# Two-pass beta/decay projection with stacked hi/lo weights and a folding matmul, and S5 tap products spread over both column halves of the PE array

A Trainium2 kernel in raw Bass, reviewed for correctness before it was run.

## The reference

~~~python
import math
import jax, jax.numpy as jnp
from jax import lax
import numpy as np
D_MODEL = 1024
BATCH = 1
SEQ = 512
DEPTH = 2
N_EVEN = (DEPTH + 1) // 2
N_ODD = DEPTH // 2
GDN_HEAD_DIM = 128
GDN_WIDTH = D_MODEL // 2
GDN_HEADS = GDN_WIDTH // GDN_HEAD_DIM
CONV_K = 4
CHUNK = 64
S5_WIDTH = D_MODEL - GDN_WIDTH
S5_GROUP = 16
S5_GROUPS = S5_WIDTH // S5_GROUP
S5_STATE = 64
SB_HEAD_DIM = 128
SB_HEADS = D_MODEL // SB_HEAD_DIM
QBLOCK = 128
FFN_HIDDEN = -(-8 * D_MODEL // (3 * 256)) * 256
EVEN_IN = 4 * GDN_WIDTH + 2 * GDN_HEADS + S5_WIDTH
NORM_EPS = 1e-6
kernel_name = "hybrid_gdn_s5_stickbreak_adaln"
def rms_norm(x, w):
    xf = x.astype(jnp.float32)
    y = xf * lax.rsqrt(jnp.mean(xf * xf, axis=-1, keepdims=True) + NORM_EPS)
    return y.astype(x.dtype) * w
def l2_normalize(x):
    return x * lax.rsqrt(jnp.sum(x * x, axis=-1, keepdims=True) + NORM_EPS)
def causal_depthwise_conv(x, w):
    k_len, ch = w.shape
    return lax.conv_general_dilated(x, w[:, None, :].astype(x.dtype), window_strides=(1,),
                                    padding=[(k_len - 1, 0)],
                                    dimension_numbers=('NWC', 'WIO', 'NWC'),
                                    feature_group_count=ch)
def gated_delta_rule_chunked(q, k, v, g, beta):
    bsz, seq, nh, dk = q.shape
    dv = v.shape[-1]
    n = seq // CHUNK
    def to_chunks(t):
        return t.reshape(bsz, n, CHUNK, nh, -1).transpose(0, 3, 1, 2, 4)
    q, k, v = to_chunks(q), to_chunks(k), to_chunks(v)
    g = to_chunks(g[..., None])[..., 0]
    beta = to_chunks(beta[..., None])[..., 0]
    gc = jnp.cumsum(g, axis=-1)
    idx = jnp.arange(CHUNK)
    incl = idx[:, None] >= idx[None, :]
    strict = idx[:, None] > idx[None, :]
    decay = jnp.exp(jnp.where(incl, gc[..., :, None] - gc[..., None, :], -jnp.inf))
    k_beta = k * beta[..., None]
    lower = jnp.where(strict, jnp.einsum('bhnid,bhnjd->bhnij', k_beta, k) * decay, 0.0)
    lhs = lower + jnp.eye(CHUNK, dtype=lower.dtype)
    rhs = jnp.concatenate([v * beta[..., None], k_beta * jnp.exp(gc)[..., None]], axis=-1)
    sol = lax.linalg.triangular_solve(lhs, rhs, left_side=True, lower=True, unit_diagonal=True)
    u, w = sol[..., :dv], sol[..., dv:]
    attn = jnp.einsum('bhnid,bhnjd->bhnij', q, k) * decay
    q_dec = q * jnp.exp(gc)[..., None]
    g_last = gc[..., -1:]
    k_dec = k * jnp.exp(g_last - gc)[..., None]
    state_decay = jnp.exp(g_last[..., 0])
    xs = tuple(jnp.moveaxis(t, 2, 0) for t in (q_dec, k_dec, u, w, attn, state_decay))
    def step(state, inp):
        qd, kd, ui, wi, ai, sd = inp
        v_new = ui - jnp.einsum('bhck,bhkv->bhcv', wi, state)
        o = jnp.einsum('bhck,bhkv->bhcv', qd, state) + jnp.einsum('bhcs,bhsv->bhcv', ai, v_new)
        state = state * sd[..., None, None] + jnp.einsum('bhck,bhcv->bhkv', kd, v_new)
        return state, o
    s0 = jnp.zeros((bsz, nh, dk, dv), jnp.float32)
    _, o = lax.scan(step, s0, xs)
    return o.transpose(1, 0, 3, 2, 4).reshape(bsz, seq, nh, dv)
def s5_layer(u, lam_re, lam_im, log_dt, b_re, b_im, c_re, c_im, d_skip, glu_w, glu_b):
    f32 = jnp.float32
    bsz, seq, _ = u.shape
    uf = u.astype(f32).reshape(bsz, seq, S5_GROUPS, S5_GROUP)
    lr, li = lam_re.astype(f32), lam_im.astype(f32)
    dt = jnp.exp(log_dt.astype(f32))[:, None]
    mag = jnp.exp(lr * dt)
    lb_re, lb_im = mag * jnp.cos(li * dt), mag * jnp.sin(li * dt)
    den = lr * lr + li * li
    num_re, num_im = lb_re - 1.0, lb_im
    f_re = (num_re * lr + num_im * li) / den
    f_im = (num_im * lr - num_re * li) / den
    br, bi = b_re.astype(f32), b_im.astype(f32)
    bb_re = f_re[..., None] * br - f_im[..., None] * bi
    bb_im = f_re[..., None] * bi + f_im[..., None] * br
    bu_re = jnp.einsum('blgh,gph->lbgp', uf, bb_re)
    bu_im = jnp.einsum('blgh,gph->lbgp', uf, bb_im)
    a_re = jnp.broadcast_to(lb_re, (seq, 1, S5_GROUPS, S5_STATE))
    a_im = jnp.broadcast_to(lb_im, (seq, 1, S5_GROUPS, S5_STATE))
    def combine(e1, e2):
        a1r, a1i, b1r, b1i = e1
        a2r, a2i, b2r, b2i = e2
        return (a1r * a2r - a1i * a2i, a1r * a2i + a1i * a2r,
                a2r * b1r - a2i * b1i + b2r, a2r * b1i + a2i * b1r + b2i)
    _, _, xr, xi = lax.associative_scan(combine, (a_re, a_im, bu_re, bu_im), axis=0)
    y = (jnp.einsum('lbgp,ghp->blgh', xr, c_re.astype(f32))
         - jnp.einsum('lbgp,ghp->blgh', xi, c_im.astype(f32))
         + d_skip.astype(f32).reshape(S5_GROUPS, S5_GROUP) * uf)
    y = jax.nn.gelu(y.reshape(bsz, seq, S5_WIDTH))
    y = y * jax.nn.sigmoid(y @ glu_w.astype(f32) + glu_b.astype(f32))
    return y.astype(u.dtype)
def even_mixer(h, w_in, conv_w, a_log, dt_bias, head_norm_w, lam_re, lam_im, log_dt,
               b_re, b_im, c_re, c_im, d_skip, glu_w, glu_b, w_out):
    bsz, seq, _ = h.shape
    W, H = GDN_WIDTH, GDN_HEADS
    proj = h @ w_in
    qkv = jax.nn.silu(causal_depthwise_conv(proj[..., :3 * W], conv_w))
    z = proj[..., 3 * W:4 * W]
    b_lin = proj[..., 4 * W:4 * W + H]
    a_lin = proj[..., 4 * W + H:4 * W + 2 * H]
    u = proj[..., 4 * W + 2 * H:]
    f32 = jnp.float32
    q, k, v = (t.astype(f32).reshape(bsz, seq, H, GDN_HEAD_DIM) for t in jnp.split(qkv, 3, axis=-1))
    q = l2_normalize(q) * (GDN_HEAD_DIM ** -0.5)
    k = l2_normalize(k)
    beta = jax.nn.sigmoid(b_lin.astype(f32))
    g = -jnp.exp(a_log.astype(f32)) * jax.nn.softplus(a_lin.astype(f32) + dt_bias.astype(f32))
    o = gated_delta_rule_chunked(q, k, v, g, beta)
    o = rms_norm(o, head_norm_w.astype(f32)) * jax.nn.silu(z.astype(f32).reshape(bsz, seq, H, GDN_HEAD_DIM))
    o = o.reshape(bsz, seq, W).astype(h.dtype)
    y_s5 = s5_layer(u, lam_re, lam_im, log_dt, b_re, b_im, c_re, c_im, d_skip, glu_w, glu_b)
    return jnp.concatenate([o, y_s5], axis=-1) @ w_out
def stick_breaking_attention(q, k, v):
    bsz, seq, nh, d = q.shape
    nb = seq // QBLOCK
    f32 = jnp.float32
    scale = d ** -0.5
    qb = q.astype(f32).reshape(bsz, nb, QBLOCK, nh, d).transpose(1, 0, 3, 2, 4)
    kh = k.astype(f32).transpose(0, 2, 1, 3)
    vh = v.astype(f32).transpose(0, 2, 1, 3)
    key_pos = jnp.arange(seq)
    def block(args):
        qi, bi = args
        q_pos = bi * QBLOCK + jnp.arange(QBLOCK)
        z = jnp.einsum('bhqd,bhkd->bhqk', qi, kh) * scale
        valid = key_pos[None, :] < q_pos[:, None]
        log_1m = jnp.where(valid, jax.nn.log_sigmoid(-z), 0.0)
        between = lax.cumsum(log_1m, axis=3, reverse=True) - log_1m
        wts = jnp.where(valid, jnp.exp(jax.nn.log_sigmoid(z) + between), 0.0)
        return jnp.einsum('bhqk,bhkd->bhqd', wts, vh)
    o = lax.map(block, (qb, jnp.arange(nb)))
    return o.transpose(1, 0, 3, 2, 4).reshape(bsz, seq, nh, d).astype(q.dtype)
def odd_mixer(h, w_in, w_out):
    bsz, seq, _ = h.shape
    q, k, v = (t.reshape(bsz, seq, SB_HEADS, SB_HEAD_DIM) for t in jnp.split(h @ w_in, 3, axis=-1))
    o = stick_breaking_attention(q, k, v)
    return o.reshape(bsz, seq, D_MODEL) @ w_out
def swiglu(h, w_in, w_out):
    gate, up = jnp.split(h @ w_in, 2, axis=-1)
    return (jax.nn.silu(gate) * up) @ w_out
def setup_inputs(seed: int = 0) -> dict:
    key = jax.random.key(seed)
    ks = iter(jax.random.split(key, 32))
    f32 = jnp.float32
    D, F = D_MODEL, FFN_HIDDEN
    G, P, Hs = S5_GROUPS, S5_STATE, S5_GROUP
    def nrm(shape, scale):
        return scale * jax.random.normal(next(ks), shape, f32)
    def unif(shape, lo, hi):
        return jax.random.uniform(next(ks), shape, f32, lo, hi)
    x = nrm((BATCH, SEQ, D), 1.0)
    c = nrm((BATCH, D), 1.0)
    ada_w = nrm((DEPTH, D, 6 * D), D ** -0.5)
    ada_b = nrm((DEPTH, 6 * D), 0.02)
    norm_mix_w = 1.0 + nrm((DEPTH, D), 0.02)
    norm_ffn_w = 1.0 + nrm((DEPTH, D), 0.02)
    ffn_w_in = nrm((DEPTH, D, 2 * F), D ** -0.5)
    ffn_w_out = nrm((DEPTH, F, D), F ** -0.5)
    hy_w_in = nrm((N_EVEN, D, EVEN_IN), D ** -0.5)
    hy_conv_w = nrm((N_EVEN, CONV_K, 3 * GDN_WIDTH), CONV_K ** -0.5)
    hy_a_log = jnp.log(unif((N_EVEN, GDN_HEADS), 1.0, 16.0))
    dt = jnp.exp(unif((N_EVEN, GDN_HEADS), math.log(1e-3), math.log(1e-1)))
    hy_dt_bias = dt + jnp.log(-jnp.expm1(-dt))
    hy_head_norm_w = 1.0 + nrm((N_EVEN, GDN_HEAD_DIM), 0.02)
    s5_lam_re = -0.5 + nrm((N_EVEN, G, P), 0.01)
    s5_lam_im = jnp.pi * jnp.arange(P, dtype=f32) + nrm((N_EVEN, G, P), 0.01)
    s5_log_dt = unif((N_EVEN, G), math.log(1e-3), math.log(1e-1))
    s5_b_re = nrm((N_EVEN, G, P, Hs), (2 * Hs) ** -0.5)
    s5_b_im = nrm((N_EVEN, G, P, Hs), (2 * Hs) ** -0.5)
    s5_c_re = nrm((N_EVEN, G, Hs, P), 0.5)
    s5_c_im = nrm((N_EVEN, G, Hs, P), 0.5)
    s5_d = nrm((N_EVEN, S5_WIDTH), 1.0)
    s5_glu_w = nrm((N_EVEN, S5_WIDTH, S5_WIDTH), S5_WIDTH ** -0.5)
    s5_glu_b = nrm((N_EVEN, S5_WIDTH), 0.02)
    hy_w_out = nrm((N_EVEN, D, D), D ** -0.5)
    sb_w_in = nrm((N_ODD, D, 3 * D), D ** -0.5)
    sb_w_out = nrm((N_ODD, D, D), D ** -0.5)
    final_norm_w = 1.0 + nrm((D,), 0.02)
    return {"x": x, "c": c, "ada_w": ada_w, "ada_b": ada_b,
            "norm_mix_w": norm_mix_w, "norm_ffn_w": norm_ffn_w,
            "ffn_w_in": ffn_w_in, "ffn_w_out": ffn_w_out,
            "hy_w_in": hy_w_in, "hy_conv_w": hy_conv_w, "hy_a_log": hy_a_log,
            "hy_dt_bias": hy_dt_bias, "hy_head_norm_w": hy_head_norm_w,
            "s5_lam_re": s5_lam_re, "s5_lam_im": s5_lam_im, "s5_log_dt": s5_log_dt,
            "s5_b_re": s5_b_re, "s5_b_im": s5_b_im, "s5_c_re": s5_c_re, "s5_c_im": s5_c_im,
            "s5_d": s5_d, "s5_glu_w": s5_glu_w, "s5_glu_b": s5_glu_b, "hy_w_out": hy_w_out,
            "sb_w_in": sb_w_in, "sb_w_out": sb_w_out, "final_norm_w": final_norm_w}
def reference(x, c, ada_w, ada_b, norm_mix_w, norm_ffn_w, ffn_w_in, ffn_w_out,
              hy_w_in, hy_conv_w, hy_a_log, hy_dt_bias, hy_head_norm_w,
              s5_lam_re, s5_lam_im, s5_log_dt, s5_b_re, s5_b_im, s5_c_re, s5_c_im,
              s5_d, s5_glu_w, s5_glu_b, hy_w_out, sb_w_in, sb_w_out, final_norm_w):
    h = x
    c_act = jax.nn.silu(c)
    for i in range(DEPTH):
        mod = (c_act @ ada_w[i] + ada_b[i])[:, None, :]
        sh_m, sc_m, gt_m, sh_f, sc_f, gt_f = jnp.split(mod, 6, axis=-1)
        hn = rms_norm(h, norm_mix_w[i]) * (1.0 + sc_m) + sh_m
        j = i // 2
        if i % 2 == 0:
            y = even_mixer(hn, hy_w_in[j], hy_conv_w[j], hy_a_log[j], hy_dt_bias[j], hy_head_norm_w[j],
                           s5_lam_re[j], s5_lam_im[j], s5_log_dt[j], s5_b_re[j], s5_b_im[j],
                           s5_c_re[j], s5_c_im[j], s5_d[j], s5_glu_w[j], s5_glu_b[j], hy_w_out[j])
        else:
            y = odd_mixer(hn, sb_w_in[j], sb_w_out[j])
        h = h + gt_m * y
        hn = rms_norm(h, norm_ffn_w[i]) * (1.0 + sc_f) + sh_f
        h = h + gt_f * swiglu(hn, ffn_w_in[i], ffn_w_out[i])
    return rms_norm(h, final_norm_w)
_drawn_inputs = setup_inputs
def setup_inputs(seed=0):
    import zlib
    import numpy as np
    out = dict(_drawn_inputs(seed))
    spreads = {}
    factors = {'norm_mix_w': 3.751,
     'norm_ffn_w': 3.116,
     'hy_head_norm_w': 8.0,
     's5_lam_re': 200.0,
     's5_glu_b': 64.0,
     'final_norm_w': 21.541,
     's5_lam_im': 24.28,
     's5_log_dt': 25.72,
     's5_b_re': 32.944,
     's5_b_im': 32.752,
     's5_c_re': 32.592,
     's5_c_im': 32.576}
    for name, (base, spread) in spreads.items():
        noise = np.random.default_rng([zlib.crc32(name.encode()), seed]).standard_normal(out[name].shape)
        drawn = base * np.exp(spread * noise) if base else spread * noise
        out[name] = __import__('jax').numpy.asarray(drawn.astype(out[name].dtype))
    for name, factor in factors.items():
        out[name] = (out[name] * factor).astype(out[name].dtype)
    return out
~~~

## The kernel before

This version passed the check below.

Parts that the change does not touch are left out, as marked.

~~~python
from contextlib import ExitStack
import numpy as np
import concourse.bass as bass
from concourse import mybir
F32 = mybir.dt.float32
F32R = mybir.dt.float32r
I32 = mybir.dt.int32
ALU = mybir.AluOpType
ACT = mybir.ActivationFunctionType
AX = mybir.AxisListType
P = 128
T = 512
D = 1024
KT = D // P
TT = T // P
F = 2816
W = 512
NH = 4
EPS = 1e-6
KB = 1024
G, GH, GP = 32, 16, 64
PAIRS = G // 2
SC = 8
NC = T // SC
HALVES = (12, 10)
FT = sum(HALVES)
B_U, B_QKV, B_Z, B_GLU, B_OUT0, B_FF0 = 0, 4, 16, 20, 24, 32
FF_UNITS = 2 * (HALVES[0] + HALVES[1]) + 2 * 16
B_SB = B_FF0 + FF_UNITS
B_OUT1 = B_SB + 24
B_FF1 = B_OUT1 + 10
GDN_STAGES = [("gr",), ("kt", "vt"), ("lt",), ("at",), ("y",), ("l",),
# ... lines 33 to 35 left out
GDN_AT = {}
# ... lines 37 to 40 left out
RING_USES = [sum(1 for q in GDN_AT.values() if q % 4 == b) for b in range(4)]
TWO_PI = 2 * np.pi
# ... lines 43 to 45 left out
PI_BELOW = float(np.nextafter(np.float32(np.pi), np.float32(0)))
LN2_1, LN2_2 = 0.693359375, -2.12194440e-4
ROUND = 12582912.0
Z_OFF = (0, T, 2 * T, T + 384)
Z_BANK, Z_COL = tuple(o // T for o in Z_OFF), tuple(o % T for o in Z_OFF)
def trunk(nc, x, c, ada_w, ada_b, norm_mix_w, norm_ffn_w, ffn_w_in, ffn_w_out, hy_w_in, hy_conv_w,
# ... lines 52 to 55 left out
    with ctx:
# ... lines 57 to 62 left out
        wlo = [at(f"wlo{s}", 48 + 8 * s, [P, 2048], F32R) for s in range(2)]
        hn_hi = at("hn_hi", 64, [P, KT, T], F32R)
        hn_lo = at("hn_lo", 80, [P, KT, T], F32R)
        gs_hi, gs_lo = at("gs_hi", 116, [P, KT, T], F32R), at("gs_lo", 162, [P, KT, T], F32R)
        ff_hi = at("ff_hi", 96, [P, 12, T], F32R)
        ff_lo = at("ff_lo", 120, [P, 12, T], F32R)
        ada1_in = [at(f"ada1_in{s}", 144 + 12 * s, [P, 3072]) for s in range(2)]
        ada1_acc = at("ada1_acc", 168, [P, 3072])
        qk_fold = at("qk_fold", 177.625, [P, 64])
        norm_fold = at("norm_fold", 180.5, [P, KT + 1, 16])
        x_tok = at("x_tok", 64, [P, TT, D])
        x_sq = at("x_sq", 154, [P, TT, D])
        x_n = at("x_n", 120, [P, KT, T])
        lam_raw = at("lam_raw", 182, [16, 4, P])
        ada_first = [at(f"ada_first{g}", o, [P, 4, D]) for g, o in enumerate((48, 96, 138, 80))]
        w_in = [at(f"w_in{n}", o, [P, PAIRS // 2, P]) for n, o in enumerate((104, 108, 138, 142))]
        b_re, b_im = (at(n, 112 + i, [P, PAIRS, GH]) for i, n in enumerate(("b_re", "b_im")))
        c_re, nc_re, nc_im = (at(n, 114 + i, [P, PAIRS, GH])
                              for i, n in enumerate(("c_re", "nc_re", "nc_im")))
        bb_re, bb_im = (at(n, 117 + i, [P, PAIRS, GH]) for i, n in enumerate(("bb_re", "bb_im")))
        w_ba = at("w_ba", 119, [P, KT, 8])
        w_ba_hi, w_ba_lo = at("w_ba_hi", 119.25, [P, KT, 8], F32R), at("w_ba_lo", 119.5, [P, KT, 8], F32R)
        u_perm = at("u_perm", 96, [P, 4, SC, NC])
        v_re = at("v_re", 120, [P, PAIRS, SC + 1, GH])
        v_im = at("v_im", 129, [P, PAIRS, SC + 1, GH])
        m_in = at("m_in", 138, [P, G, P])
        u_rows = at("u_rows", 154, [P, G, NC])
        m_pair, u_pair = (t[:, :, :].rearrange("p (i two) m -> p i two m", two=2) for t in (m_in, u_rows))
        wt_re = at("wt_re", 178, [P, PAIRS, SC, GH])
        wt_im = at("wt_im", 162, [P, PAIRS, SC, GH])
        s_re, s_im = at("s_re", 162, [P, PAIRS, NC]), at("s_im", 166, [P, PAIRS, NC])
        c_raw = at("c_raw", 170, [P, 2, 4, P])
        v_t = at("v_t", 186, [P, 6, SC + 1, GH])
        wt_t = at("wt_t", 186, [P, 1024])
        scan_a, scan_b = at("scan_a", 170, [P, 49 * PAIRS]), at("scan_b", 173.125, [P, 49 * PAIRS])
        pw_re, pw_im = (at(n, 176.25 + 0.5625 * i, [P, SC + 1, PAIRS])
                        for i, n in enumerate(("pw_re", "pw_im")))
# ... lines 100 to 118 left out
        XT, Z = diagonal("XT", 108), diagonal("Z", 136)
# ... lines 120 to 136 left out
        def small(name, shape, dt=F32):
            t = at(name, cursor[0], shape, dt)
            cursor[0] += -(-int(np.prod(shape[1:])) // 8) * 8 * 4 / KB
            return t
        ident, ones, triu, tril, below = (small(n, [P, P])
                                          for n in ("ident", "ones", "triu", "tril", "below"))
        bd_lower = small("bd_lower", [P, P])
        level = [small(f"level{i}", [P, P]) for i in range(3)]
        tmp = [small(f"tmp{i}", [P, T]) for i in range(2)]
        S = at("S", 194.5, [P, NH, P])
        sq = small("sq", [P, T])
        skip = at("skip", 194.5, [GH, G, GH])
        sq_sum = small("sq_sum", [P, T])
        diag = small("diag", [P, TT, P])
        vec_a, vec_b = at("vec_a", 174.0, [96, P]), at("vec_b", 174.5, [93, P])
        ba_row = at("ba_row", 136, [8, T])
        vb = small("vb", [P, 93])
        ada_bias = small("ada_bias", [P, 96])
        mod = small("mod", [P, 96])
        c_col, c_act = small("c_col", [P, 8]), small("c_act", [P, 8])
        n_scale = small("n_scale", [P, KT])
        cst = small("cst", [P, 2])
        shift_bias = small("shift_bias", [P, 2])
        ss, rstd = small("ss", [P, TT]), small("rstd", [P, TT])
        ba = small("ba", [P, TT, 8])
        beta, g_log, gc, gc_exp, k_fac, s_fac = (small(n, [P, TT, NH]) for n in (
            "beta", "g_log", "gc", "gc_exp", "k_fac", "s_fac"))
        g_t = [at(f"g_t{i}", 177.5 + 0.0625 * i, [P, TT, NH]) for i in range(2)]
        neg_a, dt_b = small("neg_a", [P, NH]), small("dt_b", [P, NH])
        k_root, k_gain, k_minus, q_eps = (small(n, [P, NH, TT]) for n in (
            "k_root", "k_gain", "k_minus", "q_eps"))
        o_ss, o_rn = small("o_ss", [P, NH, TT]), small("o_rn", [P, NH, TT])
        bd_upper = small("bd_upper", [P, P])
        fold_sum, mod_fold = small("fold_sum", [P, 32]), small("mod_fold", [P, 96])
        lam = at("lam", 184, [P, 12, PAIRS])
        q_pw = at("q_pw", 200.5, [P, 2, SC, PAIRS])
        g_tq = at("g_tq", 176.0, [P, 4, PAIRS])
        bb_t = at("bb_t", 175.0, [P, PAIRS, GH])
        both_re, both_im = at("both_re", 112, [P, PAIRS, 48]), at("both_im", 115, [P, PAIRS, 48])
        strict_lower, strict_upper, eye = (m_[:, 0:64] for m_ in (bd_lower, bd_upper, level[2]))
        sq_two = [sq, sq_b]
        shift_t = at("shift_t", 144, [P, KT, 256])
        tmp_o = [sq, diag[:, :, :].rearrange("p c i -> p (c i)")]
        assert base + cursor[0] * KB <= nc.sbuf_usable_end, cursor
        root_row = diag[:, :, :].rearrange("p c i -> p (c i)")
        shift_acc = root_row[:, 0:2 * P]
        scaled_hi, scaled_lo = (None, gs_hi, hn_hi, hn_hi), (None, gs_lo, hn_lo, hn_lo)
        EPS_C, ONE_C = cst[:, 0:1], cst[:, 1:2]
        TAP_BANKS, W_BANKS = (1, 7, 4, 5), (5, 7, 4)
        RAW_71_READ = 7
        PROJECT_BANKS = (7, 5, 0, 1, 2, 3)
        CONV, NMIX, NFFN, NFIN, GLUB, HNW = 0, 48, 64, 80, 88, 92
        banks = ctx.enter_context(nc.psum_tensor("banks", [P, 8, T], F32))
        bank = [banks[:, i, :] for i in range(8)]
        flat = banks[:, :, :].rearrange("p b t -> p (b t)")
        u_dram = nc.dram_tensor("u_rows_dram", [SC, W, NC], F32, kind="Internal").ap()
        y_dram = nc.dram_tensor("y_rows_dram", [SC, W, NC], F32, kind="Internal").ap()
        def sem(name):
            return ctx.enter_context(nc.semaphore(name))
# ... lines 196 to 206 left out
        first_ld = [sem(f"ada_first{g}_loaded") for g in range(8)]
        ba_rows, ba_copied = sem("ba_rows_summed"), sem("ba_rows_and_decay_rates")
        ada1_ld = [sem(f"ada1_loaded{s}") for s in range(2)]
        gate_ld = [sem(f"ada_gate{s}_loaded") for s in range(2)]
# ... lines 211 to 232 left out
        ys_hi_done, ys_done, glu_mul, mix_s5 = (sem(n) for n in (
            "ys_hi_ready", "ys_ready", "glu_product_ready", "s5_half_ready"))
        ba_in, ba_split, ba_sum = (sem(n) for n in (
            "w_ba_loaded", "w_ba_split", "ba_summed"))
        g_done, gc_sum, gc_diff, gates = (sem(n) for n in (
# ... lines 238 to 295 left out
        def _(sp):
            def load_slot(n, s, views, first=False):
                if not first:
                    sp.wait_ge(lo_done, n - 1)
# ... lines 300 to 319 left out
            for g in range(8):
                rows = ada_w[0].rearrange("(p t) n -> p t n", t=8)[:, 2 * (g % 4):2 * (g % 4) + 2, :]
                sp.dma_start(ada_first[g // 2][:, 2 * (g % 2):2 * (g % 2) + 2, :],
                             rows[:, :, (g // 4) * D:(g // 4 + 1) * D]).then_inc(first_ld[g], 16)
                if g == 3:
                    load_slot(0, 0, cols(w, U0)(0), first=True)
# ... lines 326 to 332 left out
            for part, src in enumerate((s5_c_re, s5_c_im)):
                rows = src[0].rearrange("(q g) h p -> (g h) q p", q=4)
                for two in range(2):
                    sp.dma_start(c_raw[:, part, :, 64 * two:64 * two + 64], rows).then_inc(c_raw_in, 16)
            for s in range(2):
                load_slot(2 + s, s, cols(w, 256 * s)(s))
# ... lines 339 to 347 left out
            for j in range(SC):
                sp.dma_start(u_rows[j * GH:(j + 1) * GH, :, :],
                             u_dram[j].rearrange("(g h) c -> h g c", h=GH)).then_inc(u_in, 16)
            for n in range(5, 8):
                load_slot(n, n % 2, cols(w, 256 * (n - 2))(n % 2))
# ... lines 353 to 361 left out
            for j in range(1, SC):
                sp.dma_start(m_in[j * GH:(j + 1) * GH, :, j * GH:P],
                             m_in[0:GH, :, 0:P - j * GH]).then_inc(m_done, 16)
            for t in range(2, 8):
                ada0_tile(3, t)
# ... lines 367 to 370 left out
            for i in range(SC):
# ... lines 372 to 374 left out
                sp.dma_start(y_dram[i].rearrange("(g h) c -> h g c", h=GH),
                             u_rows[i * GH:(i + 1) * GH, :, :]).then_inc(y_out, 16)
            sp.wait_ge(y_out, 128)
            for t in range(4):
# ... lines 379 to 433 left out
        def _(pe):
            def pass3(o, lh, ll, rh, rl, first, last):
                pe.matmul(o, lh, rh, start=first, stop=False)
                pe.matmul(o, lh, rl, start=False, stop=False)
# ... lines 438 to 450 left out
            def slot_ready(n):
                pe.wait_ge(lo_done, n + 1)
            def four_blocks(slot, unit, rhs_hi, rhs_lo, k_tiles=KT, first=False):
                for s in range(2):
                    slot_ready(slot + s)
# ... lines 456 to 509 left out
            def first_pair(slot, unit, n, pair, sums_at=2, rows_at=3):
# ... lines 511 to 514 left out
                for k in range(KT):
                    pe.wait_ge(sc_done, 8 * (n - 1) + k + 1)
                    for two in range(2):
                        last = pass3(bank[pair[two]][:, :], mh[:, k, two, :], ml[:, k, two, :],
                                     scaled_hi[n][:, k, :], scaled_lo[n][:, k, :], k == 0, k == KT - 1)
                        if k == KT - 1:
# ... lines 521 to 537 left out
            for n in range(3):
                last = pe.transpose(bank[5][:, 16 * n:16 * n + 16], lam_raw[:, n, :], ident[0:16, 0:16])
            last.then_inc(lam_t, 1)
            def mod_rows(part, t):
                pe.wait_ge(first_ld[4 * part + t // 2], 16)
                for half in range(2):
                    rows = slice(64 * part + 32 * half, 64 * part + 32 * half + 32)
                    last = pe.matmul(bank[4][rows, :], c_act[:, t:t + 1].to_broadcast([P, 32]),
                                     ada_first[2 * part + t // 4][:, t % 4, half * T:half * T + T],
                                     start=t == 0, stop=t == 7)
                if t == 7:
                    last.then_inc((shift_sum, rows_sum)[part], 1)
            def turned(k, src, done):
                for t in range(TT):
                    last = pe.transpose(bank[k % 4][:, t * P:(t + 1) * P], src[:, t, k * P:(k + 1) * P], ident[:, :])
                last.then_inc(done, 1)
            pe.wait_ge(x_in, 16 * TT)
# ... lines 555 to 559 left out
            pe.wait_ge(vec_in, 16 * 7)
            pe.transpose(bank[7][:, 96:192], vec_a[:, :], ident[0:96, 0:96])
            pe.transpose(bank[7][:, 192:285], vec_b[:, :], ident[0:93, 0:93]).then_inc(vec_t, 1)
            for k in range(4, KT):
                pe.wait_ge(x_done, k - 3)
# ... lines 565 to 574 left out
                    mod_rows(0, 4)
                    mod_rows(0, 5)
            mod_rows(0, 6)
            mod_rows(0, 7)
            for t in range(KT):
                mod_rows(1, t)
            pe.wait_ge(rows_copied, 1)
            for k in range(TT):
                last = pe.transpose(bank[6][:, k * P:(k + 1) * P], sq[:, k * P:(k + 1) * P], ident[:, :])
            last.then_inc(mod_sum, 1)
            pe.wait_ge(xn_done, KT)
            as_tiles_come(0, B_U, 0, (0, 1), halves)
            pe.wait_ge(lam_exp, 1)
            pe.wait_ge(ba_split, 2)
            for k in range(KT):
                last = pass3(bank[5][0:8, :], w_ba_hi[:, k, :], w_ba_lo[:, k, :], hn_hi[:, k, :],
                             hn_lo[:, k, :], k == 0, k == KT - 1)
            last.then_inc(ba_rows, 1)
            slot_ready(1)
            for j in range(2):
                gemm(2 + j, 1, j, hn_hi, hn_lo)
            pe.wait_ge(c_raw_in, 16 * 4)
            for part, b in enumerate((4, 6)):
                for q in range(4):
                    last = pe.transpose(bank[b][:, q * P:(q + 1) * P], c_raw[:, part, q, :], ident[:, :])
            last.then_inc(c_t, 1)
            def ba_turned():
                pe.wait_ge(c_done, 1)
                for t in range(TT):
                    last = pe.transpose(bank[6][:, 300 + 8 * t:308 + 8 * t], ba_row[:, t * P:(t + 1) * P],
                                        ident[0:8, 0:8])
                last.then_inc(ba_sum, 1)
            def after_second():
                w_turned(3, 3)
                ba_turned()
            def w_turned(first, n):
                pe.wait_ge(wt_done, 2)
                pe.wait_ge(ba_copied, 1)
                for q in range(first, first + n):
                    src = (wt_re, wt_im)[q // 4]
                    if q == 2:
                        pe.wait_ge(c_done, 1)
                    if q >= 3:
                        pe.wait_ge(w_done, q - 2)
                    for r in range(4):
                        i = 4 * (q % 4) + r
                        last = pe.transpose(bank[W_BANKS[q % 3]][:, r * P:(r + 1) * P],
                                            src[:, i, :, :].rearrange("p j h -> p (j h)"), ident[:, :])
                    last.then_inc(wt_t_done, 1)
            def blocks_then(slot, unit, then):
                for s in range(2):
                    slot_ready(slot + s)
                    for j in range(2):
                        r = 2 * s + j
                        pe.wait_ge(block_free, unit + r - 3)
                        gemm(r, s, j, hn_hi, hn_lo)
                        if r in then:
                            then[r]()
# ... lines 633 to 636 left out
            for part in range(2):
                for hb in range(2):
                    b = 4 + 2 * part + hb
                    for r in range(8):
                        for par in range(2):
                            i = 8 * hb + r
                            last = pe.matmul(bank[b][64 * par:64 * par + 64, r * NC:(r + 1) * NC],
                                             w_in[2 * part + hb][:, r, 64 * par:64 * par + 64],
                                             u_rows[:, 2 * i + par, :], start=True, stop=True)
                    last.then_inc(p_sum, 1)
            def squares_summed(w_):
                pe.wait_ge(qk_sum, NH * w_ + NH)
                for q in range(4):
                    last = pe.matmul(bank[6 - w_][32 * q:32 * q + 32, 0:16], fold_sum[:, :],
                                     qk_fold[:, :].rearrange("p (k q) -> p q k", q=4)[:, q, :],
                                     start=True, stop=True)
                last.then_inc(qk_cols, 1)
            def taps():
                pe.wait_ge(bb_done, 1)
                pe.wait_ge(v_done, 1)
                pe.wait_ge(g_abs, 1)
                pe.wait_ge(both_done, 1)
                pe.wait_ge(p_done, 4)
                pe.wait_ge(block_free, B_QKV + 6)
                for r in range(4):
                    for q, b in enumerate(TAP_BANKS):
                        pe.matmul(bank[b][0:48, r * P:(r + 1) * P], both_re[:, 4 * q + r, :],
                                  v_re[:, 4 * q + r, 0:SC, :], start=True, stop=False)
                    for q, b in enumerate(TAP_BANKS):
                        last = pe.matmul(bank[b][0:48, r * P:(r + 1) * P], both_im[:, 4 * q + r, :],
                                         v_im[:, 4 * q + r, 0:SC, :], start=False, stop=True)
                        if r == 3:
                            last.then_inc(k_sum, 1)
            def gate_sums():
                pe.wait_ge(k_done, 4)
                pe.wait_ge(g_done, 1)
                gl = g_log[:, :, :].rearrange("p c h -> p (c h)")
                pe.matmul(bank[7][:, 340:356], triu[:, :], gl, start=True, stop=True)
                pe.matmul(bank[7][:, 356:372], ones[:, :], gl, start=True, stop=True).then_inc(gc_sum, 1)
            blocks_then(4, B_QKV + 4, {})
            taps()
            blocks_then(6, B_QKV + 8, {0: lambda: pe.wait_ge(k_done, 2), 1: lambda: squares_summed(0),
                                       3: gate_sums})
            blocks_then(8, B_Z, {2: lambda: squares_summed(1)})
            def product(name, hd, f, n=TT):
# ... lines 682 to 687 left out
            def turn(name, hd, src):
                product(name, hd, lambda o, c_: pe.transpose(o, src[:, hd, c_, :], ident[:, :]))
            def mul(name, hd, l, r):
                product(name, hd, lambda o, c_: pe.matmul(o, l[:, hd, c_, :], r[:, hd, c_, :],
                                                          start=True, stop=True))
            def pair(name, hd, l, r):
# ... lines 694 to 696 left out
                for c_ in range(TT):
                    for t in (0, 64):
                        last = pe.matmul(bank[b][t:t + 64, 64 * c_:64 * c_ + 64], l(slice(t, t + 64), hd, c_),
                                         r(slice(t, t + 64), hd, c_), start=True, stop=True)
                last.then_inc(gdn_done, 1)
            def block_of(m_):
                return lambda rows, hd, c_: m_[rows, hd, c_, :]
            def lt_block(rows, hd, c_):
                return LT[rows, hd, c_, rows]
            def eye_block(rows, hd, c_):
                return eye[rows, :]
            def mul_pair(name, hd, l, r):
                pair(name, hd, block_of(l), block_of(r))
# ... lines 710 to 727 left out
            def lanes(r):
                for n, (_, b, _) in enumerate(slots):
                    i, par = 8 * (n // 2) + r, n % 2
                    yield bank[b][:, r * NC:], slice(64 * par, 64 * par + 64), i, 2 * i + par
            for r in range(8):
                wide = 2 if r < 7 else 1
                for o, rows, i, g in lanes(r):
                    pe.matmul(o[:, 0:wide * NC], m_in[:, g, :],
                              u_rows[:, g:g + wide, :].rearrange("p a c -> p (a c)"), start=True, stop=False)
                for o, rows, i, g in lanes(r):
                    pe.matmul(o[:, 0:wide * NC].rearrange("p (a c) -> p a c", c=NC)[:, :, 1:NC],
                              v_re[rows, i, 1:SC + 1, :], s_re[rows, i:i + wide, 0:NC - 1],
# ... lines 740 to 1084 left out
        def _(act):
# ... lines 1086 to 1123 left out
            def c_parts():
                act.wait_ge(c_t, 1)
                for par in range(2):
                    rows = slice(64 * par, 64 * par + 64)
                    for dst, b, scale in ((c_re, 4, 1.0), (nc_re, 4, -1.0), (nc_im, 6, -1.0)):
                        src = bank[b].rearrange("p (i two h) -> p i two h", two=2, h=GH)[rows, :, par, :]
                        last = act.activation(dst[rows, :, :], src, ACT.Copy, scale=scale)
                last.then_inc(c_done, 1)
            for t in range(TT):
# ... lines 1133 to 1144 left out
            act.activation(lam[:, 11, :], lam[:, 8, :], ACT.Sin)
            act.activation(lam[:, 10, :], lam[:, 7, :], ACT.Sin).then_inc(lam_trig, 1)
            act.wait_ge(factors, 1)
            for t in range(TT):
                act.activation(x_sq[:, t, :], x_tok[:, t, :], ACT.Copy, scale=rstd[:, t:t + 1]).then_inc(xn_tok, 1)
            for k in range(4, KT):
                x_copied(k)
            for k in range(KT):
                act.wait_ge(xn_t, k + 1)
                act.activation(x_n[:, k, :], bank[k % 4], ACT.Copy).then_inc(xn_done, 1)
            act.wait_ge(raw_in[0], 32)
            act.activation(whi[0][:, :], raw[0][:, :], ACT.Copy).then_inc(hi_done, 1)
            act.wait_ge(rows_sum, 1)
            act.activation(sq[:, :], bank[4][:, :], ACT.Copy).then_inc(rows_copied, 1)
            act.wait_ge(ba_in, 16)
            act.activation(w_ba_hi[:, :, :], w_ba[:, :, :], ACT.Copy).then_inc(ba_split, 1)
            def hi(n, s, width=2048, first=False):
                act.wait_ge(raw_in[s], raw_value(n))
                if not first:
                    act.wait_ge(block_done, 2 * (n - 1))
                act.activation(whi[s][:, 0:width], raw[s][:, 0:width], ACT.Copy).then_inc(hi_done, 1)
            def hi_at(n0, i, per, s, width=2048):
                act.wait_ge(raw_in[s], 32 * (n0 // 2 + 1) + 16 * per * i)
                act.wait_ge(block_done, 2 * (n0 - 1) + 2 * per * i)
                act.activation(whi[s][:, 0:width], raw[s][:, 0:width], ACT.Copy).then_inc(hi_done, 1)
            def raw_value(n):
                return 32 * (n // 2 + 1)
            def norm_hi(n, shift, k):
                act.wait_ge(h_scaled, 8 * n + k + 1)
                act.activation(hn_hi[:, k, :], tmp[k % 2][:, :], ACT.Identity,
                               bias=mod[:, shift + k:shift + k + 1]).then_inc(hi_norm, 1)
            def late_norm(n, shift, slot, unit):
# ... lines 1177 to 1187 left out
                        act.wait_ge(block_done, unit + 2)
                    norm_hi(n, shift, k)
                    if k == 4:
                        hi(slot + 2, slot % 2)
            def square(value, n, m, i=None):
                at_ = m if i is None else m + 4 * i
                act.wait_ge(block_free, value)
                act.wait_ge(sq_added, 8 * n + at_)
                act.activation(sq[:, :], h[:, at_, :], ACT.Square).then_inc(sq_done, 1)
            act.wait_ge(vec_ready, 2)
            for k in range(KT):
                act.activation(hn_hi[:, k, :], x_n[:, k, :], ACT.Identity, bias=mod[:, k:k + 1],
                               scale=n_scale[:, k:k + 1]).then_inc(hi_norm, 1)
            hi(1, 1, first=True)
            act.wait_ge(ba_rows, 1)
            act.activation(ba_row[:, :], bank[5][0:8, :], ACT.Copy).then_inc(ba_copied, 1)
            act.wait_ge(gdn_in, 32)
            act.activation(neg_a[:, :], neg_a[:, :], ACT.Exp).then_inc(ba_copied, 1)
            for r in range(4):
                act.wait_ge(block_done, B_U + r + 1)
                act.activation(u_perm[:, r, :, :], perm(bank[r]), ACT.Copy).then_inc(block_free, 1)
                if r % 2:
                    hi(2 + r // 2, r // 2)
            c_parts()
            act.preload_act_table(ACT.Silu)
            def squares(n):
                hd, w_ = n % NH, n // NH
                act.wait_ge(silu_done, n + 1)
                if n >= 2:
                    act.wait_ge(qk_sum, n - 1)
                act.activation(tmp_o[hd % 2][:, :], conv[:, w_, hd, :], ACT.Square).then_inc(qk_sq, 1)
# ... lines 1219 to 1255 left out
                    act.wait_ge(wt_t_done, q + 1)
                    act.activation(w_in[q // 2][:, 4 * (q % 2):4 * (q % 2) + 4, :],
                                   bank[W_BANKS[q % 3]].rearrange("p (i m) -> p i m", i=4), ACT.Copy)\
                       .then_inc(w_done, 1)
            qkv(0)
            for q in range(4):
                act.wait_ge(p_sum, q + 1)
                dst = (s_re, s_im)[q // 2]
                act.activation(dst[:, 8 * (q % 2):8 * (q % 2) + 8, :],
                               bank[4 + q].rearrange("p (i c) -> p i c", c=NC), ACT.Copy).then_inc(p_done, 1)
            qkv(1)
            act.wait_ge(m_zero, 1)
            for q, b in enumerate(TAP_BANKS):
                act.wait_ge(k_sum, q + 1)
                for par in range(2):
                    rows = slice(32 * par, 32 * par + GH)
                    act.activation(m_pair[0:GH, 4 * q:4 * q + 4, par, :],
                                   bank[b][rows, :].rearrange("p (g m) -> p g m", g=4), ACT.Copy).then_inc(k_done, 1)
            first_tap(2, 0)
            act.wait_ge(g_abs, 1)
            step(act.activation(g_t[0][:, :, :], g_t[0][:, :, :], ACT.Exp, scale=-1.0))
            act.activation(g_t[0][:, :, :], g_t[0][:, :, :], ACT.Ln, bias=ONE_C).then_inc(g_ln, 1)
            act.activation(beta[:, :, :], ba[:, :, 0:NH], ACT.Sigmoid).then_inc(g_ln, 1)
            act.preload_act_table(ACT.Silu)
            qkv(2)
            act.wait_ge(gc_diff, 1)
            act.activation(gc_exp[:, :, :], gc[:, :, :], ACT.Exp)
            act.activation(k_fac[:, :, :], k_fac[:, :, :], ACT.Exp)
            act.activation(s_fac[:, :, :], s_fac[:, :, :], ACT.Exp).then_inc(gates, 1)
            act.wait_ge(qk_cols, 4)
            act.activation(k_root[:, :, :], k_root[:, :, :], ACT.Sqrt).then_inc(k_root_done, 1)
# ... lines 1287 to 1365 left out
            def ffn(layer, slot, unit, n):
                act.preload_act_table(ACT.Silu)
                hidden = FT * layer
                for half, n_f in enumerate(HALVES):
                    def hidden_tiles(i, first=False):
                        for s in range(2):
                            m = hidden + 2 * i + s
# ... lines 1373 to 1524 left out
        def _(dve):
# ... lines 1526 to 1530 left out
            TTO, TS, STT = dve.tensor_tensor, dve.tensor_scalar, dve.scalar_tensor_tensor
            MUL, ADD, SUB, MAX, MIN = ALU.mult, ALU.add, ALU.subtract, ALU.max, ALU.min
# ... lines 1533 to 1631 left out
            def root_spread(n):
                dve.wait_ge(sd_done, root_value(n))
                step(dve.reciprocal(rstd[:, :], rstd[:, :]))
                for c_ in range(TT):
                    TS(diag[:, c_, :], ident[:, :], rstd[:, c_:c_ + 1], None, MUL).then_inc(factors, 1)
            def normed(n, k):
                dve.wait_ge(factors, scale_value(n))
# ... lines 1639 to 1642 left out
            def normed_lo(n, shift, k):
                dve.wait_ge(hi_norm, 8 * n + k + 1)
                STT(hn_lo[:, k, :], tmp[k % 2][:, :], mod[:, shift + k:shift + k + 1],
                    hn_hi[:, k, :].bitcast(F32), ADD, SUB).then_inc(hn_done, 1)
            def sums_cleared():
                dve.memset(sq_sum[:, :], 0.0).then_inc(sq_added, 1)
# ... lines 1649 to 1694 left out
            def w_rows(part, half):
                a_, b_, dst, op = ((pr, pi, wt_re, SUB), (pi, pr, wt_im, ADD))[part]
                ii = slice(8 * half, 8 * half + 8)
                def b4(x_):
                    return x_[:, ii, :].unsqueeze(2).to_broadcast([P, 8, SC, GH])
                def p4(x_):
                    return x_[:, ii, :].unsqueeze(3).to_broadcast([P, 8, SC, GH])
                d_ = dst[:, ii, :, :]
                t_ = wt_t[:, :].rearrange("p (i j h) -> p i j h", i=8, j=SC)
# ... lines 1704 to 1720 left out
                bank[6].rearrange("p (k g r) -> p g k r", k=4, g=4)[:, :, :, 0],
                ada_bias[:, 0:16].rearrange("p (g k) -> p g k", k=4), ADD).then_inc(mod_done, 1)
            dve.wait_ge(mod_done, 1)
            STT(n_scale[:, :], mod[:, 8:16], 1.0, vb[:, NMIX:NMIX + 8], ADD, MUL).then_inc(vec_ready, 1)
            dve.wait_ge(vec_ready, 2)
            dve.wait_ge(xn_done, KT)
            for k in range(KT):
                if k >= 2:
                    dve.wait_ge(hn_done, k - 1)
                TS(tmp[k % 2][:, :], x_n[:, k, :], n_scale[:, k:k + 1], mod[:, k:k + 1], MUL, ADD)\
                    .then_inc(h_scaled, 1)
                dve.wait_ge(hi_norm, k + 1)
                dve.wait_ge(h_scaled, k + 1)
                TTO(hn_lo[:, k, :], tmp[k % 2][:, :], hn_hi[:, k, :].bitcast(F32), SUB).then_inc(hn_done, 1)
            dve.wait_ge(ba_split, 1)
            TTO(w_ba_lo[:, :, :], w_ba[:, :, :], w_ba_hi[:, :, :].bitcast(F32), SUB).then_inc(ba_split, 1)
            lo(1, 1)
            dve.wait_ge(bc_in, 16 * 4)
            f_re = f_co[:, 0, :].unsqueeze(2).to_broadcast([P, PAIRS, GH])
            f_im = f_co[:, 1, :].unsqueeze(2).to_broadcast([P, PAIRS, GH])
            t0 = bb_t[:, :, :]
            step(TTO(t0, b_im[:, :, :], f_im, MUL))
            step(TTO(bb_re[:, :, :], b_re[:, :, :], f_re, MUL))
            step(TTO(bb_re[:, :, :], bb_re[:, :, :], t0, SUB))
            step(TTO(t0, b_re[:, :, :], f_im, MUL))
            step(TTO(bb_im[:, :, :], b_im[:, :, :], f_re, MUL))
            TTO(bb_im[:, :, :], bb_im[:, :, :], t0, ADD).then_inc(bb_done, 1)
            dve.wait_ge(bb_done, 1)
            w_rows(0, 0)
            w_rows(0, 1)
            lo(2, 0)
# ... lines 1752 to 1754 left out
            def v_rows(which, chunk):
                ii = slice((0, 6, 11)[chunk], (6, 11, 16)[chunk])
                n = ii.stop - ii.start
                def c4(x_):
                    return x_[:, ii, :].unsqueeze(2).to_broadcast([P, n, SC + 1, GH])
                def p4(x_):
                    return x_[:, :, ii].rearrange("p k i -> p i k").unsqueeze(3).to_broadcast([P, n, SC + 1, GH])
                dst, a_, b_ = ((v_re, c_re, nc_im), (v_im, nc_im, nc_re))[which]
                t_, d_ = v_t[:, 0:n, :, :], dst[:, ii, :, :]
# ... lines 1764 to 1793 left out
            dve.wait_ge(gdn_in, 32)
            dve.wait_ge(ba_copied, 2)
            a4 = ba[:, :, NH:2 * NH]
            step(TTO(a4, a4, dt_b[:, :].unsqueeze(1).to_broadcast([P, TT, NH]), ADD))
# ... lines 1798 to 1803 left out
            dve.wait_ge(v_done, 1)
            for src_, dst_, last_ in ((bb_re, both_re, 0), (bb_im, both_im, 1)):
                step(dve.memset(dst_[:, :, :], 0.0))
                dve.tensor_copy(dst_[0:64, :, 0:GH], src_[0:64, :, :])
                last = dve.tensor_copy(dst_[64:P, :, 32:48], src_[64:P, :, :])
                if last_:
# ... lines 1810 to 1838 left out
            step(TTO(skip[:, :, :], skip[:, :, :], ident[0:GH, 0:GH].unsqueeze(1).to_broadcast([GH, G, GH]), MUL))
            TTO(m_in[0:GH, :, 0:GH], m_in[0:GH, :, 0:GH], skip[:, :, :], ADD).then_inc(skip_done, 1)
            dve.wait_ge(skip_done, 1)
            conv_block(2, 1)
# ... lines 1843 to 2023 left out
            def ffn(layer, slot, unit, n, gate):
                hidden = FT * layer
                for half, n_f in enumerate(HALVES):
                    if layer == 0:
                        if half == 1:
                            mod_parts(3, 6, 3)
                            step(dve.memset(ada1_acc[:, :], 0.0))
                    def hidden_tiles(i, ada_i=None, with_gate=False, first=False):
                        for s in range(2):
                            m = hidden + 2 * i + s
# ... lines 2034 to 2230 left out
        def _(pool):
# ... lines 2232 to 2236 left out
            MUL, ADD, SUB = ALU.mult, ALU.add, ALU.subtract
# ... lines 2238 to 2243 left out
            step(pool.memset(ident[:, :], 0.0))
            select(ident[:, :], [[-1, P]], 0, 1, ALU.not_equal, 1.0).then_inc(consts, 1)
            pool.memset(pw_re[:, 0, :], 1.0)
            pool.memset(pw_im[:, 0, :], 0.0).then_inc(consts, 1)
# ... lines 2248 to 2294 left out
            xi = s_im[:, :, :].rearrange("p i (b s) -> p i b s", s=8)
            def advance(dr, di, sr, si, cr, ci, shape, last_b=False):
                n = int(np.prod(shape))
                ta, tb = scan_a[:, 0:n], scan_b[:, 0:n]
# ... lines 2299 to 2375 left out
_INS = ["x", "c", "ada_w", "ada_b", "norm_mix_w", "norm_ffn_w", "ffn_w_in", "ffn_w_out", "hy_w_in",
# ... lines 2377 to 2379 left out
def kernel(**inputs):
# ... lines 2381 to 2384 left out
    for name in _INS:
        v = np.ascontiguousarray(inputs[name])
        arrays[f"in_{name}_dram"] = v
        args.append(nc.dram_tensor(f"in_{name}_dram", v.shape, mybir.dt.from_np(v.dtype),
                                   kind="ExternalInput").ap())
    args.append(nc.dram_tensor("out_0_dram", (1, T, D), F32, kind="ExternalOutput").ap())
# ... lines 2391 to 2394 left out
~~~

## The change

The small 8-column projection for beta and decay stacks the high and low weight parts into one 16-column stationary operand. This takes two matmuls per K tile instead of three. The two row groups are added during the turn to token-major by multiplying with a 16×8 folding matrix built from the identity. The S5 tap products of odd quarters move to output partitions 64–111, so that neighbouring tap matmuls land in different column tiles and can overlap.

~~~diff
--- before.py
+++ after.py
@@ -80,9 +80,10 @@
         c_re, nc_re, nc_im = (at(n, 114 + i, [P, PAIRS, GH])
                               for i, n in enumerate(("c_re", "nc_re", "nc_im")))
         bb_re, bb_im = (at(n, 117 + i, [P, PAIRS, GH]) for i, n in enumerate(("bb_re", "bb_im")))
         w_ba = at("w_ba", 119, [P, KT, 8])
-        w_ba_hi, w_ba_lo = at("w_ba_hi", 119.25, [P, KT, 8], F32R), at("w_ba_lo", 119.5, [P, KT, 8], F32R)
+        w_ba_both = at("w_ba_both", 119.25, [P, KT, 16], F32R)
+        w_ba_hi, w_ba_lo = w_ba_both[:, :, 0:8], w_ba_both[:, :, 8:16]
         u_perm = at("u_perm", 96, [P, 4, SC, NC])
         v_re = at("v_re", 120, [P, PAIRS, SC + 1, GH])
         v_im = at("v_im", 129, [P, PAIRS, SC + 1, GH])
         m_in = at("m_in", 138, [P, G, P])
@@ -148,9 +149,9 @@
         skip = at("skip", 194.5, [GH, G, GH])
         sq_sum = small("sq_sum", [P, T])
         diag = small("diag", [P, TT, P])
         vec_a, vec_b = at("vec_a", 174.0, [96, P]), at("vec_b", 174.5, [93, P])
-        ba_row = at("ba_row", 136, [8, T])
+        ba_row = at("ba_row", 136, [16, T])
         vb = small("vb", [P, 93])
         ada_bias = small("ada_bias", [P, 96])
         mod = small("mod", [P, 96])
         c_col, c_act = small("c_col", [P, 8]), small("c_act", [P, 8])
@@ -166,8 +167,9 @@
         k_root, k_gain, k_minus, q_eps = (small(n, [P, NH, TT]) for n in (
             "k_root", "k_gain", "k_minus", "q_eps"))
         o_ss, o_rn = small("o_ss", [P, NH, TT]), small("o_rn", [P, NH, TT])
         bd_upper = small("bd_upper", [P, P])
+        ba_fold = at("ba_fold", 119.75, [16, 8])
         fold_sum, mod_fold = small("fold_sum", [P, 32]), small("mod_fold", [P, 96])
         lam = at("lam", 184, [P, 12, PAIRS])
         q_pw = at("q_pw", 200.5, [P, 2, SC, PAIRS])
         g_tq = at("g_tq", 176.0, [P, 4, PAIRS])
@@ -586,10 +588,10 @@
             as_tiles_come(0, B_U, 0, (0, 1), halves)
             pe.wait_ge(lam_exp, 1)
             pe.wait_ge(ba_split, 2)
             for k in range(KT):
-                last = pass3(bank[5][0:8, :], w_ba_hi[:, k, :], w_ba_lo[:, k, :], hn_hi[:, k, :],
-                             hn_lo[:, k, :], k == 0, k == KT - 1)
+                pe.matmul(bank[5][0:16, :], w_ba_both[:, k, :], hn_hi[:, k, :], start=k == 0, stop=False)
+                last = pe.matmul(bank[5][0:8, :], w_ba_hi[:, k, :], hn_lo[:, k, :], start=False, stop=k == KT - 1)
             last.then_inc(ba_rows, 1)
             slot_ready(1)
             for j in range(2):
                 gemm(2 + j, 1, j, hn_hi, hn_lo)
@@ -600,10 +602,10 @@
             last.then_inc(c_t, 1)
             def ba_turned():
                 pe.wait_ge(c_done, 1)
                 for t in range(TT):
-                    last = pe.transpose(bank[6][:, 300 + 8 * t:308 + 8 * t], ba_row[:, t * P:(t + 1) * P],
-                                        ident[0:8, 0:8])
+                    last = pe.matmul(bank[6][:, 300 + 8 * t:308 + 8 * t], ba_row[:, t * P:(t + 1) * P],
+                                     ba_fold[:, :], start=True, stop=True)
                 last.then_inc(ba_sum, 1)
             def after_second():
                 w_turned(3, 3)
                 ba_turned()
@@ -650,8 +652,10 @@
                     last = pe.matmul(bank[6 - w_][32 * q:32 * q + 32, 0:16], fold_sum[:, :],
                                      qk_fold[:, :].rearrange("p (k q) -> p q k", q=4)[:, q, :],
                                      start=True, stop=True)
                 last.then_inc(qk_cols, 1)
+            def tap_rows(q):
+                return slice(64 * (q % 2), 64 * (q % 2) + 48)
             def taps():
                 pe.wait_ge(bb_done, 1)
                 pe.wait_ge(v_done, 1)
                 pe.wait_ge(g_abs, 1)
@@ -659,12 +663,12 @@
                 pe.wait_ge(p_done, 4)
                 pe.wait_ge(block_free, B_QKV + 6)
                 for r in range(4):
                     for q, b in enumerate(TAP_BANKS):
-                        pe.matmul(bank[b][0:48, r * P:(r + 1) * P], both_re[:, 4 * q + r, :],
+                        pe.matmul(bank[b][tap_rows(q), r * P:(r + 1) * P], both_re[:, 4 * q + r, :],
                                   v_re[:, 4 * q + r, 0:SC, :], start=True, stop=False)
                     for q, b in enumerate(TAP_BANKS):
-                        last = pe.matmul(bank[b][0:48, r * P:(r + 1) * P], both_im[:, 4 * q + r, :],
+                        last = pe.matmul(bank[b][tap_rows(q), r * P:(r + 1) * P], both_im[:, 4 * q + r, :],
                                          v_im[:, 4 * q + r, 0:SC, :], start=False, stop=True)
                         if r == 3:
                             last.then_inc(k_sum, 1)
             def gate_sums():
@@ -1156,9 +1160,9 @@
             act.activation(whi[0][:, :], raw[0][:, :], ACT.Copy).then_inc(hi_done, 1)
             act.wait_ge(rows_sum, 1)
             act.activation(sq[:, :], bank[4][:, :], ACT.Copy).then_inc(rows_copied, 1)
             act.wait_ge(ba_in, 16)
-            act.activation(w_ba_hi[:, :, :], w_ba[:, :, :], ACT.Copy).then_inc(ba_split, 1)
+            act.activation(w_ba_hi, w_ba[:, :, :], ACT.Copy).then_inc(ba_split, 1)
             def hi(n, s, width=2048, first=False):
                 act.wait_ge(raw_in[s], raw_value(n))
                 if not first:
                     act.wait_ge(block_done, 2 * (n - 1))
@@ -1199,9 +1203,9 @@
                 act.activation(hn_hi[:, k, :], x_n[:, k, :], ACT.Identity, bias=mod[:, k:k + 1],
                                scale=n_scale[:, k:k + 1]).then_inc(hi_norm, 1)
             hi(1, 1, first=True)
             act.wait_ge(ba_rows, 1)
-            act.activation(ba_row[:, :], bank[5][0:8, :], ACT.Copy).then_inc(ba_copied, 1)
+            act.activation(ba_row[:, :], bank[5][0:16, :], ACT.Copy).then_inc(ba_copied, 1)
             act.wait_ge(gdn_in, 32)
             act.activation(neg_a[:, :], neg_a[:, :], ACT.Exp).then_inc(ba_copied, 1)
             for r in range(4):
                 act.wait_ge(block_done, B_U + r + 1)
@@ -1267,9 +1271,9 @@
             act.wait_ge(m_zero, 1)
             for q, b in enumerate(TAP_BANKS):
                 act.wait_ge(k_sum, q + 1)
                 for par in range(2):
-                    rows = slice(32 * par, 32 * par + GH)
+                    rows = slice(64 * (q % 2) + 32 * par, 64 * (q % 2) + 32 * par + GH)
                     act.activation(m_pair[0:GH, 4 * q:4 * q + 4, par, :],
                                    bank[b][rows, :].rearrange("p (g m) -> p g m", g=4), ACT.Copy).then_inc(k_done, 1)
             first_tap(2, 0)
             act.wait_ge(g_abs, 1)
@@ -1732,9 +1736,10 @@
                 dve.wait_ge(hi_norm, k + 1)
                 dve.wait_ge(h_scaled, k + 1)
                 TTO(hn_lo[:, k, :], tmp[k % 2][:, :], hn_hi[:, k, :].bitcast(F32), SUB).then_inc(hn_done, 1)
             dve.wait_ge(ba_split, 1)
-            TTO(w_ba_lo[:, :, :], w_ba[:, :, :], w_ba_hi[:, :, :].bitcast(F32), SUB).then_inc(ba_split, 1)
+            TTO(ba_fold[:, :], ident[0:16, 0:8], ident[0:16, 8:16], ADD)
+            TTO(w_ba_lo, w_ba[:, :, :], w_ba_hi.bitcast(F32), SUB).then_inc(ba_split, 1)
             lo(1, 1)
             dve.wait_ge(bc_in, 16 * 4)
             f_re = f_co[:, 0, :].unsqueeze(2).to_broadcast([P, PAIRS, GH])
             f_im = f_co[:, 1, :].unsqueeze(2).to_broadcast([P, PAIRS, GH])
~~~

## The check

The check is the build for the chip, then a run in the instruction-level simulator with its race detector on. The run must end, and the outputs must be finite and agree with the reference within bounds. The ways it can end:

A. it passes
B. a data race: two accesses to the same memory (SBUF, PSUM or DRAM) that nothing orders, a PSUM bank conflict among them
C. a semaphore race: a wait that different increments can meet, or an increment or clear that is not ordered with a wait and can change what the wait sees
D. deadlock or hang: instructions wait on each other for ever, whether the build finds the cycle, the simulator stops, or the run times out
E. NaN or inf turns up in an output or on the way
F. wrong values: finite, but they differ from the reference by more than the check allows
G. a read of memory that was never written or still holds another tile's data, or an access out of bounds
H. the build refuses the kernel: no space, an operand or instruction that the hardware rules do not allow, or a check of the builder such as low-precision accumulation
I. the chip stops the program with an error

## The review, before the run

**Stacked projection, bank 5.** The first matmul writes `bank[5][0:16, :]` with `start=k == 0`. The second adds into `bank[5][0:8, :]` with `start=False`. The start covers all 512 columns of the quadrant, so both later writes accumulate.
- Rows 0–7 hold hi·hi + hi·lo, and rows 8–15 hold lo·hi. These are the same three terms as `pass3`.
- Bank 5 held the lambda transposes, which `pe.wait_ge(lam_exp, 1)` guards. Those transposes span all partitions, so rows 8–15 need nothing new.
- ACT reads after `ba_rows`. The next PE write of bank 5, in `w_turned`, waits `ba_copied` ≥ 1.

**Unstopped rows.** This place deserves the least trust. The only `stop=True` is on a matmul that writes rows 0–7; no matmul that writes rows 8–15 carries one. By the Trainium skill's PSUM page, the last flag does nothing on the chip and a synchronised mid-group read is allowed. The output products, unchanged here, start a group over `o[:, 0:wide * NC]` and then add only to columns 1..NC-1 of each NC-wide block. A follow-up narrower than its start is therefore already accepted along columns. Along partitions the shown code has no such precedent. A simulator that tracked open groups per partition could object.

**`w_ba_both`.** It takes 8·16·4 = 512 bytes at 119.25, so 119.25–119.75, exactly the two old tiles. ACT writes columns 0–7 and increments `ba_split`. DVE waits for 1, writes columns 8–15 and increments it again. PE waits for 2. Both writers emit F32R, and slicing and bitcasting an AP are used elsewhere.

**`ba_fold`.** It takes 32 bytes at 119.75. The shown neighbours are `w_ba_both`, ending at 119.75, and `v_re`, starting at 120.
- Some allocations are hidden, so an overlap there cannot be fully excluded. Later users of this range such as `ff_hi` come far behind the PE read.
- Its DVE write has no increment of its own. The next DVE instruction increments `ba_split`, and PE waits for 2 long before `ba_turned`. The same in-order idiom carries `gc_exp` and `k_fac` behind `gates`.
- `ident` is ready, because DVE has already waited `xn_done`, which follows PE transposes that read `ident`.
- Values: `ident[0:16, 0:8] + ident[0:16, 8:16]` has a one exactly where r mod 8 = c. The product gives row c plus row c+8.

**`ba_row`.** It is still 2 KB per partition at 136–138, now on 16 partitions. `v_im` (129–138) reuses those bytes on all 128 partitions, so the order that protected partitions 0–7 protects 8–15. ACT fills all 16 rows.

**Turn in bank 6.** The four matmuls write the same columns 300–331 as the old transposes. Each is complete with start and stop, and no group is open in that bank. `c_done` orders them after ACT's reads of bank 6. The operands are fp32, and multiplying by one and zero loses nothing that matters.

**Taps.** `tap_rows(q)` gives 0:48 or 64:112. A 48-column output fits a 64-wide column tile at 64. The `p_sum` products already write fp32 outputs at 64 with K = 128.
- Banks 1, 7, 4 and 5 are freed over all partitions by `block_free` ≥ B_QKV + 6 and `p_done` ≥ 4.
- Each bank has one open group at a time: all four real products of an r, then all four imaginary ones.
- ACT reads rows 64–79 and 96–111 for odd q, matching columns 0–15 and 32–47 of `both_re` and `both_im`. Start partitions 64 and 96 are legal, and 32 → 0 already worked.

**Reuse after the taps.** There are still eight `k_done` increments. Bank 1 is guarded by `k_done` ≥ 2, and bank 7 by `k_done` ≥ 4 in `gate_sums`. `g_done` follows ACT's `g_ln`, which comes after all tap copies, so bank 5 is clear before `squares_summed(1)`.

**Semaphores.** No count or wait changed, so no new hang or ambiguous wait appears.

Chances: A 0.83, B 0.04, C 0.01, D 0.01, E 0.01, F 0.03, G 0.02, H 0.04, I 0.01.

Forecast: A

## The result

The version passed the check. It also gave the right result on a Trainium2 chip.

## Which parts matter

Each of these was run through the same check:

- the change without its part at lines 590 to 605 (from `last = pass3(bank[5][0:8, :], w_ba_hi[:, k, :], w_ba_lo[:, k, :], hn_h`) of the kernel before: was refused by the build ("AssertionError: matmul contraction dimension (K) mismatch: lhsT has 16, rhs has 8 /   line 635, in _: blocks_then(2, B_QKV, {0: lambda: w_turned(0, 3), 1: after_second, 2: lambda: w_turned(6, 2)}) /   line 634, in blocks_then: then[r]()")
- the change without its part at lines 1160 to 1203 (from `act.activation(w_ba_hi[:, :, :], w_ba[:, :, :], ACT.Copy).then_inc(ba_`) of the kernel before: was refused by the build ("AssertionError: activation partition size mismatch: AP[0] has 16 partitions, AP[1] has 8 partitions /   line 2396, in kernel: trunk(nc, *args) /   line 1088, in trunk: @block.scalar")
- the change without its part at lines 1271 to 1736 (from `rows = slice(32 * par, 32 * par + GH)`) of the kernel before: read memory that it had not written, or went out of bounds ("RuntimeError: Attempt to read data for sbuf tensor ba_fold_202 (id: 159) accessed memory that's uninitialized")

## Why

The version passes because each widened write has a matching widened read, and every new value is ordered by a wait that already existed.

**Stacked projection in bank 5.** The 16-row matmul comes first, with `start=k == 0`. The 8-row matmul follows with `start=False`. The start therefore initialises rows 0–15 over all columns, and later writes add to them.
- Rows 0–7 collect hi·hi and hi·lo, and rows 8–15 collect lo·hi, so the three products of `pass3` remain.
- Issuing the 8-row matmul first, as the only start, would have been a dangerous slip. By the Trainium skill's PSUM page, a matmul write sets the written bits of a whole 32-partition quadrant. On the chip the 16-row matmul would then have added to old data in rows 8–15 (not run).
- No matmul that writes rows 8–15 has `stop=True`. The pass shows that the check accepts this in the kernel as it stands, with the last 8-row matmul's `stop=True` in the same bank and quadrant.

**Sixteen rows through to the fold.** ACT must copy `bank[5][0:16, :]` into the 16-row `ba_row`. The run that kept the old ACT lines was refused: "activation partition size mismatch: AP[0] has 16 partitions, AP[1] has 8 partitions". The turn must contract over 16 rows. The run that kept the old PE lines was refused: "matmul contraction dimension (K) mismatch: lhsT has 16, rhs has 8". Left exactly as they were, these old lines cannot pass silently.

**`ba_fold`.** The sum `ident[0:16, 0:8] + ident[0:16, 8:16]` has a one where r mod 8 equals c, so the matmul adds row c and row c+8.
- The DVE write has no increment of its own. The DVE instruction behind it, the write of `w_ba_lo`, carries `.then_inc(ba_split, 1)`, and PE passes `pe.wait_ge(ba_split, 2)` long before `ba_turned`. The race detector raised nothing.
- The run without the parts at lines 1271 to 1736 lacked this write and stopped with "Attempt to read data for sbuf tensor ba_fold_202 (id: 159) accessed memory that's uninitialized". The write is the tile's only source.
- Its 32 bytes at 119.75 lie between `w_ba_both`, which ends at 119.75, and `v_re`, which starts at 120.

**Taps.** For odd q, `tap_rows(q)` gives partitions 64–111, and ACT reads 64–79 and 96–111 by the same 64·(q % 2) offset. Odd q means banks 7 and 5.
- Both were outputs of the `p_sum` products over all 128 partitions, and `pe.wait_ge(p_done, 4)` holds the taps until ACT has read them.
- Each q still gives one `k_sum` and two `k_done`, so the waits for 2 and 4 keep their meaning for banks 1 and 7.
- Moving the writes without moving the reads would have made ACT copy older contents of rows 0–15 and 32–47, probably finite and wrong (not run).

**What the evidence does not settle.** The third run also restored the old tap reads, but it stopped at `ba_fold`, which PE reads before the taps. No run isolates the tap move. No run isolates the missing stop, or tries `ba_fold` without the increment behind it. Nothing shown measures whether neighbouring taps now overlap.

## On a chip

The chip run gave the right result, so the missing `stop=True` on the 16-row matmuls and the tap outputs at partition 64 held there, in agreement with the skill's PSUM page, by which the last flag has no observable effect. A simulator pass alone would have left open how the physical written bits and overlapping tap matmuls behave, and how often the chip run was repeated and what time was saved are not shown.

## The review in hindsight

The forecast was right. The deciding step was to take the order of the two projection matmuls and find that "The start covers all 512 columns of the quadrant, so both later writes accumulate". Beside it stood the check that `ba_fold` has an increment behind it on the same engine and a PE wait for that increment.

The review named the unstopped rows as the place to trust least and gave three reasons for accepting them: the flag does nothing on the chip, a synchronised read in the middle of a group is allowed, and a follow-up narrower than its start already existed along columns. It admitted that no precedent along partitions was visible. The pass closed that doubt.

It also traced reader and writer of the taps together, for odd q, and checked the counts of `k_done` against the later uses of banks 1 and 7. That pairing has no separate run behind it, so the reading is supported by the pass and the chip run only as a whole. No real flaw in the steps stands out.

## What to carry to other kernels

When operands are stacked to save a matmul, make the widest write the one that starts the group, and follow the extra rows through copy, turn and fold. Shape checks caught a copy or a contraction left at the old height here, and an unwritten-memory check caught the missing fold matrix. When an output moves to other partitions, trace its reader with the same index formula, and check that whatever was last in those partitions has been read. A run with several parts left out shows only its first failure, so parts that act later remain untested by it.
